# A change to a kernel

A Trainium2 kernel in raw Bass. Each change is traced through the code before it is run; then its result is given, and at the end why.

## The inputs

From the reference program:

~~~python
D_MODEL = 1024
BATCH = 1
SEQ = 256
DEPTH = 1
PLE_DIM = 256
D_POOL = 512
POOL_WINDOWS = (2, 4, 8, 16)
N_POOL_GROUPS = len(POOL_WINDOWS)
POOL_GROUP = D_POOL // N_POOL_GROUPS
D_ATTN = D_MODEL - D_POOL
N_HEADS = 8
HEAD_DIM = D_ATTN // N_HEADS
MOBA_BLOCK = 256
MOBA_TOPK = 3
Q_CHUNK = 32
NUM_BUCKETS = 32
MAX_DISTANCE = 128
D_FF = 2816
CONV_WIDTH = 3
EPS = 1e-6
D_IN = D_POOL + 3 * D_ATTN
DEPTH_2 = 2
CONV_WIDTH_2 = 512
CONV_K = 3
SWA_HEADS = 8
SWA_KV_HEADS = 2
SWA_HEAD_DIM = 64
WINDOW = 128
SWA_BLOCK = 128
GLA_HEADS = 4
GLA_DK = 64
GLA_DV = 128
GLA_GATE_RANK = 16
GLA_GATE_TAU = 16.0
GLA_CHUNK = 64
MLA_HEADS = 4
MLA_Q_RANK = 256
MLA_KV_RANK = 128
MLA_NOPE = 64
MLA_ROPE = 32
MLA_V = 128
MLA_BLOCK = 128
ROPE_THETA = 10000.0
D_FF_2 = ((-(-8 * D_MODEL // 3) + 255) // 256) * 256
ALPHA = (2.0 * DEPTH_2) ** 0.25
BETA = (8.0 * DEPTH_2) ** -0.25
LN_EPS = 1e-5
RMS_EPS = 1e-6
N_EVEN = (DEPTH_2 + 1) // 2
N_ODD = DEPTH_2 // 2
EVEN_IN = sum(EVEN_SPLITS)
def setup_inputs(seed=0):
    out = dict(first_inputs(seed))
    for name, value in second_inputs(seed + 1).items():
        if name != "x":
            out[name + "_2"] = value
    return out
def setup_inputs(seed=0):
    import zlib
    import numpy as np
    out = dict(_drawn_inputs(seed))
    spreads = {}
    factors = {'conv_b': 3.52,
     'ev_sinks_2': 8.0,
     'od_gla_w_gate_2': 3.902,
     'od_gla_b_gate_2': 8.0,
     'od_gla_norm_g_2': 8.0,
     'od_mla_q_norm_g_2': 8.0,
     'od_mla_kv_norm_g_2': 8.0}
    for name, (base, spread) in spreads.items():
        noise = np.random.default_rng([zlib.crc32(name.encode()), seed]).standard_normal(out[name].shape)
        drawn = base * np.exp(spread * noise) if base else spread * noise
        out[name] = __import__('jax').numpy.asarray(drawn.astype(out[name].dtype))
    for name, factor in factors.items():
        out[name] = (out[name] * factor).astype(out[name].dtype)
    return out
~~~

## The kernel

This version passes the check below. Parts that the changes do not touch are left out, as marked.

~~~python
from contextlib import ExitStack
import math
import numpy as np
import concourse.bass as bass
from concourse import mybir
F32 = mybir.dt.float32
F32R = mybir.dt.float32r
U8 = mybir.dt.uint8
ALU = mybir.AluOpType
ACT = mybir.ActivationFunctionType
AX_X = mybir.AxisListType.X
P = 128
SEQ = 256
D = 1024
NCH = D // P
PLE = 256
HEADS, DH = 8, 64
# ... lines 18 to 20 left out
RMS_EPS, LN_EPS = 1e-6, 1e-5
BUCKETS, MAX_DISTANCE = 32, 128
GLA_H, GLA_CHUNK, GLA_TAU = 4, 64, 16.0
MLA_H, MLA_QK = 4, 96
NEG, LOWEST = -1e30, -3e38
UNIT = 1024
SLOTS = 6
# ... lines 28 to 39 left out
def centred(u):
    for first in (U_EV_OUT, U_OD_OUT):
        if first <= u < first + 8:
            return True
    for first in (U_FFN2, U_FFN3):
# ... lines 45 to 57 left out
class Cursor:
# ... lines 59 to 65 left out
    def leave(self, turns):
        assert self.n - self.start == self.per, (self.n, self.start, self.per)
        self.n, self.turn = self.start + self.per * turns, None
class Chain:
    def __init__(self, eng, sem):
        self.eng, self.sem, self.count = eng, sem, Cursor()
    def done(self, ins):
        self.count.n += 1
        return ins.then_inc(self.sem, 1)
    def settle(self):
        self.eng.wait_ge(self.sem, self.count.at())
def build(nc, d, out):
    with ExitStack() as ctx:
        def sb(name, shape, dt=F32):
            return ctx.enter_context(nc.sbuf_tensor(name, shape, dt))
        def sem(name):
            return ctx.enter_context(nc.semaphore(name))
        raw = sb("raw", [P, SLOTS, UNIT])
        w_hi = sb("w_hi", [P, SLOTS, UNIT], F32R)
        w_lo = sb("w_lo", [P, SLOTS, UNIT], F32R)
# ... lines 86 to 89 left out
        mix_hi = sb("mix_hi", [P, NCH, SEQ], F32R)
        mix_lo = sb("mix_lo", [P, NCH, SEQ], F32R)
        y = sb("y", [P, NCH, SEQ])
        sq = sb("sq", [P, NCH, SEQ])
        proj = sb("proj", [P, 16, SEQ])
        vtok = sb("vtok", [P, 2, 512])
        rinv = sb("rinv", [P, 512])
# ... lines 97 to 102 stand in the diff
        pair_stat = sb("pair_stat", [P, 2, 16])
        work = sb("work", [P, 17, SEQ])
        row_mean = sb("row_mean", [P, SLOTS])
        shift_col = sb("shift_col", [P, 4])
        x_sum = sb("x_sum", [P, 4, SEQ])
        vec = sb("vec", [P, N_VEC])
        ident = sb("ident", [P, P])
# ... lines 110 to 119 left out
        ps = ctx.enter_context(nc.psum_tensor("ps", [P, 8, 512], F32))
# ... lines 121 to 129 left out
        h_hi, h_lo = mix_hi[:, 0:2, :], mix_lo[:, 0:2, :]
        p_hi, p_lo = mix_hi[:, 2:4, :], mix_lo[:, 2:4, :]
# ... lines 132 to 138 left out
        key_query = proj[:, 4:8, :].rearrange("p a t -> p (a t)")
        faded = [flat[:, 3072:4096], proj[:, 12:16, :].rearrange("p a t -> p (a t)")]
        wide = bias[:, :, :].rearrange("p a b -> p (a b)")
        mq = wide[:, 0:1024].rearrange("p (h t) -> p h t", h=4)
# ... lines 143 to 164 stand in the diff
        def chunk(b, c):
            return ps[:, b, c * SEQ:c * SEQ + SEQ]
        def acc(c):
            return chunk(c // 2, c % 2)
        def pair(t, i):
            return t[:, 2 * i:2 * i + 2, :]
        def bank2(b):
            return ps[:, b, :].rearrange("p (c t) -> p c t", c=2)
        def vcol(name, c, n=1):
            at = VEC[name] + c
            return vec[:, at:at + n]
        def fp(ap):
            return ap.bitcast(F32)
        def over(ap, n):
            return ap.unsqueeze(1).to_broadcast([ap.shape[0], n, ap.shape[1]])
# ... lines 180 to 189 left out
        def _(sp):
            sp.dma_start(vec[:], d["vec"]).then_inc(S["vec_loaded"], 16)
            sp.dma_start(pair(x, 0), pair(d["x"], 0)).then_inc(x_loaded[0], 16)
            sp.dma_start(raw[:, 0, :], d["stream"][0]).then_inc(raw_loaded[0], 16)
            for i in range(1, 4):
                sp.dma_start(pair(x, i), pair(d["x"], i)).then_inc(x_loaded[i], 16)
# ... lines 196 to 207 left out
            for i in range(4):
                sp.wait_ge(S["result_ready"], i + 1)
                sp.dma_start(pair(out, i), pair(x, i)).then_inc(S["out_stored"], 16)
            sp.wait_ge(S["out_stored"], 64)
# ... lines 212 to 215 left out
        def _(pool):
            own = Chain(pool, S["x_own"])
            def chained(ins):
                own.done(ins)
                own.settle()
            def inverse_root(i):
# ... lines 222 to 236 stand in the diff
            pool.memset(minus_half[:], -0.5).then_inc(S["pool_const"], 1)
            pool.memset(pad_b[:, :, 0:16], 0.0).then_inc(S["pool_const"], 1)
            pool.memset(pad_c[:, :, 0:16], 0.0).then_inc(S["pool_const"], 1)
            pool.memset(u_pad[:, :, 0:16], 0.0).then_inc(S["pool_const"], 1)
            inverse_root(0)
# ... lines 242 to 253 left out
            def sum_x(j=None):
# ... lines 255 to 258 left out
                pool.tensor_tensor(x_sum[:, 0, :], x_sum[:, 0, :], x_sum[:, 1, :], ALU.add).then_inc(S["x_summed"], 1)
# ... lines 260 to 264 left out
            def normed_x(gain, shift, layer, scaled, j):
                pool.wait_ge(S["rinv_copied"], scaled)
# ... lines 267 to 270 left out
                for c in range(NCH):
                    chunk_passed(j + 6 + c)
                    pool.tensor_scalar(x[:, c, :], sq[:, c, :], vcol(gain, layer * 8 + c),
                                       vcol(shift, layer * 8 + c), ALU.mult, ALU.add).then_inc(S["x_normed"], 1)
                norms[0] += 1
# ... lines 276 to 302 stand in the diff
            def take():
                pe.wait_ge(S["split_done"], unit.at(1))
                return unit.n % SLOTS
            def given(last):
                last.then_inc(S["units_done"], 1)
                unit.n += 1
            def three(o, wh, wl, xh, xl, start, stop, **kw):
                pe.matmul(o, wh, xh, start=start, stop=False, **kw)
                pe.matmul(o, wh, xl, start=False, stop=False, **kw)
                return pe.matmul(o, wl, xh, start=False, stop=stop, **kw)
            def first_chunks(o, p, operand, hi=op_hi, lo=op_lo):
                slots = (unit.n % SLOTS, (unit.n + 1) % SLOTS)
                for part in (((0,), (1,)) if operand == 0 else ((0, 1),)):
                    pe.wait_ge(S["split_done"], unit.at(part[-1] + 1))
                    for k in range(NCH):
                        if k % 2 == 0:
                            pe.wait_ge(S["norm_hi"], 4 * operand + k // 2 + 1)
                        w = slice(k * P, k * P + P)
                        for i in part:
                            s, dst = slots[i], (o, p)[i]
                            pe.matmul(dst, w_hi[:, s, w], hi[:, k, :], start=k == 0, stop=False)
                            pe.matmul(dst, w_lo[:, s, w], hi[:, k, :], start=False, stop=False)
                for k in range(NCH):
                    if k % 2 == 0:
                        pe.wait_ge(S["operand_ready"], 4 * operand + k // 2 + 1)
                    w = slice(k * P, k * P + P)
                    m = [pe.matmul(dst, w_hi[:, s, w], lo[:, k, :], start=False, stop=k == NCH - 1)
                         for dst, s in zip((o, p), slots)]
                for last in m:
                    given(last)
            def out_chunk(o, hi=op_hi, lo=op_lo):
                s = take()
                for k in range(NCH):
# ... lines 336 to 346 stand in the diff
                if half != 0:
                    given(m)
            def token_unit(n, xh, xl, k0, kn, last, s=None, col=0, banks=(4, 5)):
                s = take()
# ... lines 351 to 365 left out
            def token_means(b, cols):
                parts = [(col, w, src) for col, w, chunks in cols for src in chunks]
                for i, (col, w, src) in enumerate(parts):
                    src = src() if callable(src) else src
# ... lines 370 to 372 left out
                m.then_inc(S["stat_done"], 1)
            def square_mean(b):
                def src(c):
                    if c % 4 == 0:
                        sums[0] += 1
                        pe.wait_ge(S["sq_summed"], sums[0])
                    return sq[:, c, :]
                token_means(b, [(0, 0, [lambda c=c: src(c) for c in (0, 1, 4)])])
            sums = [0]
            def spread(places):
                spreads[0] += 1
                pe.wait_ge(S["tok_rinv_ready"], spreads[0])
                for i, (col, b, at) in enumerate(places):
                    m = pe.matmul(bank(b, at, P), tok_rinv[:, col:col + 1].to_broadcast([P, P]), ident[:],
# ... lines 387 to 395 stand in the diff
                    out_chunk(bank(4 + 2 * c, 0, n), hi, lo)
# ... lines 397 to 403 stand in the diff
                square_mean(0)
                out_chunk(bank(6, 0, n), hi, lo)
                spread([(0, 0, SEQ), (1, 0, SEQ + P)])
                out_chunk(bank(7, 0, n), hi, lo)
                pe.wait_ge(S["rinv_copied"], scaled)
                down(0, j + 1, first=True)
                up(0)
                down(1, j + 2)
                up(1)
                turns = NFF // 2 - 3
                with pe.Fori(0, turns) as i:
                    unit.enter(i, 6)
                    down(0, i * 2 + (j + 3))
                    up(0)
                    down(1, i * 2 + (j + 4))
                    up(1)
                    unit.leave(turns)
                down(0, j + NFF - 3)
                up(0)
                if shifted:
                    pe.wait_ge(S["h_ready"], j + NFF - 2)
                    mean_of_x(chunk(6, 0))
                down(1, j + NFF - 2)
                if shifted:
                    pe.wait_ge(S["x_mean_copied"], x_means[0])
                up(1)
                down(0, j + NFF - 1)
                down(1, j + NFF, last=True)
                hidden.n += NFF
# ... lines 433 to 440 left out
            def pair_turn(g, mixed):
                pe.wait_ge(S["pair_scaled"], g + 1)
                pe.wait_ge(S["mix_ready"], mixed)
# ... lines 444 to 447 left out
            def pair_values(g, v):
                pe.wait_ge(S["pair_copied"], g + 1)
                rows, t = (slice(0, 64), slice(64, 128)), pair_probT[:, g % 2]
                for e in range(2):
                    pe.matmul(ps[rows[e], 6, 384:512], v(e, 0), t[:, e, 0:P], start=True, stop=True, skip_group_check=True)
                for e in range(2):
                    pe.matmul(ps[rows[e], 7, 384:512], v(e, 0), t[:, e, P:SEQ], start=True, stop=False, skip_group_check=True)
                for e in range(2):
# ... lines 456 to 461 stand in the diff
            for c in range(12):
                if c >= 4:
                    pe.wait_ge(S["evac"], EV_IN + c - 3)
                if c == 0:
# ... lines 466 to 480 left out
            for i in range(4):
                if i == 3:
                    pe.wait_ge(S["evac"], EV_IN + 12)
                    moba_scores(0)
                token_unit(512, op_hi, op_lo, 2 * i, 2, i == 3, banks=(6, 7))
                if i == 1:
                    pe.wait_ge(S["late_loaded"], 16 * len(late_consts))
                    pe.wait_ge(S["pooled"], 1)
                    pe.wait_ge(S["evac"], EV_IN + 10)
                    for g in range(4):
# ... lines 491 to 531 stand in the diff
                if c == 0:
                    first_chunks(chunk(0, 0), chunk(1, 0), 3)
                elif c > 1:
                    out_chunk(chunk(c % 4, 0))
# ... lines 536 to 541 left out
            pe.wait_ge(S["evac"], EV_EVEN + 17)
            swa_scores(0)
            pe.wait_ge(S["evac"], EV_EVEN + 18)
# ... lines 545 to 551 left out
            pe.wait_ge(S["evac"], EV_EVEN + 19)
# ... lines 553 to 572 left out
            first, second = slice(0, 64), slice(64, 128)
# ... lines 574 to 698 left out
            def gla_filler(c, mixed, half=None):
                pe.wait_ge(S["mix_ready"], mixed)
# ... lines 701 to 716 left out
            pe.wait_ge(S["mix_ready"], 22)
            mla_values(1)
            mix_filler(5, 22)
            mix_filler(6, 24)
            mix_filler(7, 24)
# ... lines 722 to 728 stand in the diff
            own = Chain(act, S["act_step"])
            unit, split, head_count, hidden = (Cursor() for _ in range(4))
            def split_hi():
                s, turn = split.n % SLOTS, split.n // SLOTS
                act.wait_ge(raw_loaded[s], 16 * turn + 16 if split.turn is None else split.turn * 16 + (16 * turn + 16))
                if split.turn is not None or split.n >= SLOTS:
                    act.wait_ge(S["units_done"], split.at(1 - SLOTS))
                if centred(split.n):
                    own.done(act.activation(w_hi[:, s, :], raw[:, s, :], ACT.Copy, scale=-1.0 / D,
                                            accum_out=row_mean[:, s:s + 1]))
# ... lines 739 to 750 left out
            def acc_complete(b):
                if b < 3:
                    accs[0] += 1
                    act.wait_ge(S["acc_done"], accs[0])
                else:
                    unit_done()
# ... lines 757 to 762 stand in the diff
                    if gain is None:
                        m = act.activation(pair(op_hi, i), pair(src, i), ACT.Copy)
                    else:
# ... lines 766 to 772 stand in the diff
            def normed_operand(gain, shift, layer):
                accs[0] += 3
                act.wait_ge(S["units_done"], unit.at(-2))
                act.activation(op_hi_wide[:, :, SEQ:], vcol(shift, layer * 8, 8).unsqueeze(2).to_broadcast([P, NCH, 2]),
                               ACT.Copy).then_inc(S["shift_hi"], 1)
                for i in range(4):
                    act.wait_ge(S["z_ready"], ln[0] * 4 + i + 1)
                    for c in (2 * i, 2 * i + 1):
                        m = act.activation(op_hi[:, c, :], y[:, c, :], ACT.Copy, scale=vcol(gain, layer * 8 + c))
                    m.then_inc(S["norm_hi"], 1)
# ... lines 783 to 786 left out
            def copy_mean(n, b=6):
                act.wait_ge(S["x_mean"], n)
                act.activation(x_mean_sb, chunk(b, 0), ACT.Copy).then_inc(S["x_mean_copied"], 1)
            def copy_out(dst, src, func=ACT.Copy, scale=1.0):
                act.activation(dst, src, func, scale=scale).then_inc(S["evac"], 1)
# ... lines 792 to 802 left out
            def pair_copy(g):
# ... lines 804 to 806 left out
                act.activation(pair_probT[:, g % 2], ps[:, 6:8, 0:384], ACT.Copy).then_inc(S["pair_copied"], 1)
# ... lines 808 to 825 left out
            def feed_forward(convolve, late=0, mean=0):
                j0 = hidden.n
                def hidden_chunk(c, j):
                    for part in range(2):
                        step(ahead=not skip[0])
                        skip[0] -= skip[0] > 0
                    act.wait_ge(S["conv_done"], j + (j0 + 1))
                    if convolve:
                        m = act.activation(gate[:, c, :], conv[:, c, :], ACT.Gelu_apprx_tanh)
                    else:
                        m = act.activation(gate[:, c, :], gate_n[:, c, :], ACT.Silu, bias=shift_col[:, c:c + 1])
                    m.then_inc(S["gate_act"], 1)
                skip = [late]
                hidden_chunk(0, 0)
                hidden_chunk(1, 1)
                step()
                hidden_chunk(0, 2)
                step()
                hidden_chunk(1, 3)
                turns = NFF // 2 - 3
                per = sum(centred(split.n + i) for i in range(6))
                with act.Fori(0, turns) as i:
                    unit.enter(i, 6)
                    split.enter(i, 6)
                    own.count.enter(i, per)
                    step()
                    hidden_chunk(0, i * 2 + 4)
                    step()
                    hidden_chunk(1, i * 2 + 5)
                    unit.leave(turns)
                    split.leave(turns)
                    own.count.leave(turns)
                step()
                hidden_chunk(0, NFF - 2)
                if mean:
                    copy_mean(mean)
                step()
                hidden_chunk(1, NFF - 1)
                step(ahead=not late)
                step(ahead=not late)
                hidden.n = j0 + NFF
# ... lines 867 to 871 left out
            for i in range(4):
# ... lines 873 to 875 left out
                m.then_inc(S["norm_hi"], 1)
# ... lines 877 to 886 left out
                        act.dma_start(ap, d[name]).then_inc(S["late_loaded"], 16)
            v_units = unit.n
            def moba_values_ready():
                act.wait_ge(S["units_done"], v_units)
# ... lines 891 to 913 stand in the diff
                unit_done()
                copy_out(proj[:, c, :] if c < 16 else (swa_k, swa_v)[c - 16], chunk(c % 4, 0),
                         scale=DH ** -0.5 if 12 <= c < 16 else 1.0)
                if c == 9:
# ... lines 918 to 925 left out
            def fade(i):
# ... lines 927 to 929 left out
                act.activation(gee[:, i % 2, :], bank(6 + i % 2), ACT.Exp, scale=1.0 / GLA_TAU).then_inc(S["fade"], 1)
            for c in range(10):
# ... lines 932 to 939 left out
                if c == 4:
                    for i in range(4):
                        act.wait_ge(S["x_scaled"], i + 1)
                        for k in (2 * i, 2 * i + 1):
                            act.activation(x[:, k, :], sq[:, k, :], ACT.Identity, bias=vcol("ln_ffn_b", k),
                                           scale=vcol("ln_ffn_g", k)).then_inc(S["x_normed"], 1)
# ... lines 946 to 951 left out
                if c == 7:
                    for i in range(4):
                        act.wait_ge(S["x_normed"], 8 + 2 * i + 2)
                        act.activation(pair(mix_hi, i), pair(x, i), ACT.Copy).then_inc(S["vop_hi"], 1)
                if c == 8:
                    act.wait_ge(S["evac"], EV_ODD + 8)
                    own.done(act.activation(sq[:, 4:6, :], proj[:, 0:2, :], ACT.Square))
                    act.activation(sq[:, 6, :], proj[:, 3, :], ACT.Square).then_inc(S["mla_sq"], 1)
# ... lines 960 to 964 left out
            act.activation(op_hi[:, 4:7, :], y[:, 0:3, :], ACT.Copy).then_inc(S["mla_hi"], 1)
# ... lines 966 to 974 left out
            for b in range(2):
                m = act.activation(mq[0:64, 2 * b:2 * b + 2, :], ps[0:64, b, :].rearrange("p (c t) -> p c t", c=2), ACT.Copy,
                                   scale=MLA_QK ** -0.5)
            m.then_inc(S["mla_evac"], 1)
            act.wait_ge(S["evac"], EV_ODD + 10)
# ... lines 980 to 983 left out
            for a in range(2):
                act.activation(pair(sq, a), bank2(2 + a), ACT.Square).then_inc(S["gla_sq"], 1)
# ... lines 986 to 988 left out
            for i in range(2):
                step()
                unit_done()
                act.activation(proj[:, 10 + i, :], chunk(7 - i, 0), ACT.Silu).then_inc(S["gr_done"], 1)
# ... lines 993 to 1012 left out
            for i in range(4):
                act.wait_ge(S["z_ready"], ln[0] * 4 + i + 1)
                squares(i, pair(y, i))
            for i in range(4):
                act.wait_ge(S["scaled"], i + 1)
                for c in (2 * i, 2 * i + 1):
                    m = act.activation(x[:, c, :], sq[:, c, :], ACT.Identity, bias=vcol("ln_ffn_b", 8 + c))
                m.then_inc(S["result_ready"], 1)
            assert unit.n == UNITS and split.n == UNITS, (unit.n, split.n)
        @block.vector
# ... lines 1023 to 1029 stand in the diff
                if centred(split.n):
                    m = dve.scalar_tensor_tensor(w_lo[:, s, :], raw[:, s, :], row_mean[:, s:s + 1], fp(w_hi[:, s, :]),
                                                 ALU.add, ALU.subtract)
                else:
                    m = dve.tensor_tensor(w_lo[:, s, :], raw[:, s, :], fp(w_hi[:, s, :]), ALU.subtract)
# ... lines 1035 to 1042 left out
            def chained(ins):
                own.done(ins)
                own.settle()
            def acc_complete(b):
                if b < 3:
                    accs[0] += 1
                    dve.wait_ge(S["acc_done"], accs[0])
                else:
                    unit_done()
            accs = [0]
            def sum_squares(half):
                i = 2 * half
                sq_seen[0] += 2
                dve.wait_ge(S["sq_ready"], sq_seen[0])
                m = dve.tensor_tensor(pair(sq, i), pair(sq, i), pair(sq, i + 1), ALU.add)
                if half:
                    chained(m)
# ... lines 1060 to 1077 stand in the diff
                if callable(src):
                    for c in (2 * i, 2 * i + 1):
                        m = src(c)
# ... lines 1081 to 1116 stand in the diff
            def layer_norm(gain, shift, layer, final=False):
                k = ln.n
                ln.n += 1
                if not final:
# ... lines 1121 to 1125 left out
                for b in range(4):
                    acc_complete(b)
                    dve.scalar_tensor_tensor(pair(y, b), pair(x, b), ALPHA, bank2(b), ALU.mult, ALU.add
                                             ).then_inc(S["z_ready"], 1)
                if final:
# ... lines 1131 to 1136 left out
                    dve.wait_ge(S["spread_done"], stats.n)
# ... lines 1138 to 1148 left out
            def put_mix(c, n, src, to_hi=mix_hi, to_lo=mix_lo):
                hi, lo = to_hi[:, c:c + n, :], to_lo[:, c:c + n, :]
                chained(dve.tensor_copy(hi, src))
                dve.tensor_tensor(lo, src, fp(hi), ALU.subtract).then_inc(S["mix_ready"], n)
# ... lines 1153 to 1157 left out
            def pair_shift(g, tile, sink):
# ... lines 1159 to 1162 left out
                for b, cols in enumerate((slice(0, P), slice(P, 384))):
                    for e in range(2):
                        i = 2 * b + e
                        m = dve.tensor_tensor_reduce(pair_logit[:, r, e, cols], ps[:, 4 + e, cols], tile[:, e, cols], 1.0,
                                                     vcol("sinks", g % 4 + 4 * e) if sink else LOWEST, ALU.add, ALU.max,
                                                     accum_out=pair_stat[:, r, i:i + 1])
# ... lines 1169 to 1193 left out
            def pair_mix(g, turned):
# ... lines 1195 to 1197 left out
                src = ps[:, 6:8, 384:512][:, :, ::-1] if turned else ps[:, 6:8, 384:512]
                chained(dve.tensor_copy(hi, src))
                dve.tensor_tensor(lo, src, fp(hi), ALU.subtract).then_inc(S["mix_ready"], 1)
# ... lines 1201 to 1219 left out
                step()
            def copy_rinv(b):
                rinvs[0] += 1
                dve.wait_ge(S["spread_done"], stats.n)
# ... lines 1224 to 1231 stand in the diff
                copy_rinv(0)
            def split_p():
                dve.wait_ge(S["p_hi_done"], 1)
                dve.tensor_tensor(p_lo, pt[:], fp(p_hi), ALU.subtract).then_inc(S["p_split"], 1)
            def feed_forward(convolve, late=0):
                j0 = hidden.n
                skip = [late]
                def wcol(at, j):
                    return vec[:, bass.ds(j + (VEC["conv_w"] + at), 1)] if not isinstance(j, int) else \
                        vec[:, j + VEC["conv_w"] + at:j + VEC["conv_w"] + at + 1]
# ... lines 1242 to 1248 stand in the diff
                            skip[0] -= skip[0] > 0
                        if part == 0:
                            unit_done()
                            g = gate_n[:, c, :]
                            if convolve:
# ... lines 1254 to 1258 left out
                                dve.scalar_tensor_tensor(conv[:, c, 2:], g[:, 0:SEQ - 2], wcol(0, j), conv[:, c, 2:],
                                                         ALU.mult, ALU.add).then_inc(S["conv_done"], 1)
# ... lines 1261 to 1303 left out
            for i in range(4):
# ... lines 1305 to 1309 left out
                m.then_inc(S["operand_ready"], 1)
# ... lines 1311 to 1316 left out
            for c in range(16):
                step()
                if c == 0:
# ... lines 1320 to 1323 left out
                    dve.wait_ge(S["spread_done"], 1)
                    chained(dve.tensor_copy(rinv[:, 0:SEQ], chunk(6, 1)))
                if 4 <= c < 8:
# ... lines 1327 to 1329 left out
                    dve.scalar_tensor_tensor(q_out[:, :, ::-1], q_in, DH ** -0.5, q_rinv, ALU.mult, ALU.mult
                                             ).then_inc(S["evac"], 1)
                elif c < 12:
                    unit_done()
                    dve.tensor_tensor(u_pad[:, c, 16:] if c < 4 else proj[:, c, :], chunk(c % 4, 0), rinv[:, 0:SEQ],
                                      ALU.mult).then_inc(S["evac"], 1)
                if c == 5:
                    dve.wait_ge(S["evac"], EV_IN + 4)
# ... lines 1338 to 1354 left out
                if c == 14:
                    dve.wait_ge(S["pool_mixed"], 1)
                    for g in range(4):
                        src = chunk(g // 2, g % 2)
                        chained(dve.tensor_scalar(mix_hi[:, g, :], src, vcol("pool_scale", g), None, ALU.mult))
                        dve.scalar_tensor_tensor(mix_lo[:, g, :], src, vcol("pool_scale", g), fp(mix_hi[:, g, :]),
                                                 ALU.mult, ALU.subtract).then_inc(S["mix_ready"], 1)
# ... lines 1362 to 1376 stand in the diff
            for i in range(4):
                lo_piece(i, x)
            for c in range(18):
                step()
                if c == 12:
                    dve.wait_ge(S["evac"], EV_EVEN + 12)
# ... lines 1383 to 1498 left out
            turned, scale = sq[lo_q, 4:8, :], MLA_QK ** -0.5
# ... lines 1500 to 1602 left out
def constants():
# ... lines 1604 to 1606 left out
    half = BUCKETS // 2
# ... lines 1608 to 1658 left out
~~~

## The check

Each version is built for the chip and then run in the instruction-level simulator with its race detector on. The run must end, and the outputs must be finite and agree with the reference within bounds. A version can fail by a data race, a semaphore race, a deadlock, NaN or inf, wrong values, a read of memory that it has not written, or a refusal by the build. The simulator fills memory that was never written with NaN and refuses most reads of bytes that still belong to an earlier tile.

## Change 1, to the kernel above

~~~diff
--- before.py
+++ after.py
@@ -97,6 +97,9 @@
         tok_var = sb("tok_var", [P, 8])
         tok_rinv = sb("tok_rinv", [P, 8])
         tok_ffn = sb("tok_ffn", [P, 2])
+        row_sq = sb("row_sq", [P, 4])
+        row_var = sb("row_var", [P, 2])
+        row_root = sb("row_root", [P, 2])
         first = sb("first", [P, 1])
         minus_half = sb("minus_half", [P, 8])
         bias = sb("bias", [P, HEADS, 384])
@@ -143,22 +146,24 @@
         mk = wide[:, 1024:2048].rearrange("p (h t) -> p h t", h=4)
         mv = wide[:, 2048:3072].rearrange("p (t n) -> p t n", t=2)
         swa_k, swa_v = y[:, 0, :], y[:, 1, :]
+        y_tok = y[:, :, :].rearrange("p a b -> p (a b)").rearrange("p (t n) -> p t n", t=2)
         gla_o = proj[:, 12:16, :].rearrange("p (a c) t -> p a (c t)", a=2)
         names = """vec_loaded consts_loaded late_loaded pool_const table_ready table_copied table_stored bias_loaded
             pair_scored pair_read pair_shift pair_exp pair_scaled pair_turned pair_copied pair_summed v_turned
             split_hi_done split_done units_done sq_ready sq_summed mean_done
-            stat_done var_ready tok_rinv_ready spread_done x_ready norm_hi operand_ready acc_free z_ready centred evac
+            stat_done var_ready tok_rinv_ready spread_done x_ready norm_hi operand_ready z_ready centred evac
+            row_sq_ready row_var_ready row_root_ready rows_dve rows_act rows_turned
             pooled pool_mixed mix_ready conv_done gate_act h_ready scaled
             p_hi_done p_split sig_done gate_z softplus_done gate_summed span_done fade faded faded_cleared
             level_done level_kept v_copied gla_out gla_sq gla_copied gla_normed gr_done
             mla_sq mla_normed rinv_ready mla_hi mla_split rope_done mla_evac
             shift_hi x_own x_scaled x_normed x_summed x_mean x_mean_copied x_centred vop_hi vop_lo
-            act_step dve_step result_ready acc_done pool_step rinv_copied out_stored""".split()
+            act_step dve_step result_ready acc_done rinv_copied out_stored""".split()
         S = {n: sem(n) for n in names}
         raw_loaded = [sem(f"raw_loaded_{s}") for s in range(SLOTS)]
         EV_IN, EV_EVEN, EV_ODD = 0, 14, 14 + 19
         x_loaded = [sem(f"x_loaded_{i}") for i in range(4)]
-        STATISTICS = (2, 2, 2, 2, 2, 2, 4, 8, 2, 2)
+        STATISTICS = (2, 2, 2, 2, 4, 8, 2, 2)
         x_mean_sb = x_sum[:, 1, :]
         def bank(b, a=0, n=512):
             return ps[:, b, a:a + n]
@@ -222,15 +227,12 @@
                 n = STATISTICS[i]
                 pool.wait_ge(S["var_ready"], i + 1)
                 m = pool.tensor_tensor(tok_rinv[:, 0:n], tok_var[:, 0:n], minus_half[:, 0:n], ALU.pow)
-                if i == 2:
-                    m.then_inc(S["pool_step"], 1)
-                    pool.wait_ge(S["pool_step"], 1)
-                    m = pool.tensor_copy(tok_ffn[:], tok_rinv[:, 0:2])
-                if i == 3:
-                    m.then_inc(S["pool_step"], 1)
-                    pool.wait_ge(S["pool_step"], 2)
-                    m = pool.tensor_tensor(tok_rinv[:, 0:2], tok_rinv[:, 0:2], tok_ffn[:], ALU.mult)
                 m.then_inc(S["tok_rinv_ready"], 1)
+            def row_roots(n):
+                for t in range(2):
+                    pool.wait_ge(S["row_var_ready"], 2 * n + t + 1)
+                    pool.tensor_tensor(row_root[:, t:t + 1], row_var[:, t:t + 1], minus_half[:, 0:1], ALU.pow
+                                       ).then_inc(S["row_root_ready"], 1)
             pool.memset(mean_w[:, 0, :], 1.0 / D).then_inc(S["pool_const"], 1)
             pool.memset(mean_w[:, 1, :], 1.0 / 256).then_inc(S["pool_const"], 1)
             pool.memset(mean_w[:, 2, :], 1.0 / 128).then_inc(S["pool_const"], 1)
@@ -276,27 +278,28 @@
                 pool.wait_ge(S["x_normed"], 8 * norms[0])
                 sum_x(j + 14)
             norms = [0]
-            for i in range(1, 4):
-                inverse_root(i)
+            row_roots(0)
+            inverse_root(1)
+            row_roots(1)
             pool.wait_ge(S["operand_ready"], 16)
             sum_x()
             centre_x(1)
-            inverse_root(4)
+            inverse_root(2)
             normed_x("ln_mix_g", "ln_mix_b", 0, 2, NFF)
             centre_x(2)
             pool.memset(faded[0], 0.0).then_inc(S["faded_cleared"], 1)
-            inverse_root(5)
+            inverse_root(3)
             norms[0] += 1
             pool.wait_ge(S["x_normed"], 8 * norms[0])
             sum_x()
-            inverse_root(6)
+            inverse_root(4)
             pool.wait_ge(S["vop_lo"], 4)
             centre_x(3)
-            inverse_root(7)
-            inverse_root(8)
+            inverse_root(5)
+            inverse_root(6)
             normed_x("ln_mix_g", "ln_mix_b", 1, 4, 2 * NFF)
             centre_x(4)
-            inverse_root(9)
+            inverse_root(7)
         @block.tensor
         def _(pe):
             unit, sq_count, hidden, head_count = Cursor(), Cursor(), Cursor(), Cursor()
@@ -336,11 +339,36 @@
                     w = slice(k * P, k * P + P)
                     m = three(o, w_hi[:, s, w], w_lo[:, s, w], hi[:, k, :], lo[:, k, :], k == 0, k == NCH - 1)
                 given(m)
-            def in_chunk(xh, xl, first, last, by_bank=True, half=None):
+            def row_chunk(xh, xl, first, last, half=None):
+                s = take()
+                for t in range(2) if half is None else (half,):
+                    a, b = xh[:, t * P:t * P + P], xl[:, t * P:t * P + P]
+                    for f in range(2):
+                        n = slice(f * 512, f * 512 + 512)
+                        pe.matmul(bank(2 * t + f), a, w_hi[:, s, n], start=first, stop=False)
+                        pe.matmul(bank(2 * t + f), a, w_lo[:, s, n], start=False, stop=False)
+                        m = pe.matmul(bank(2 * t + f), b, w_hi[:, s, n], start=False, stop=last)
+                        if last and t + f < 2:
+                            m.then_inc(S["acc_done"], 1)
+                if half != 0:
+                    given(m)
+            def turn_rows(n):
+                for f in range(2):
+                    for t in range(2):
+                        if f == 0 and t == 1:
+                            pe.wait_ge(S["rows_act"], n + 1)
+                        else:
+                            pe.wait_ge(S["rows_dve"], 3 * n + (2, 3)[f])
+                        for c in range(4 * f, 4 * f + 4):
+                            m = pe.transpose(ps[:, c // 2, c % 2 * SEQ + t * P:c % 2 * SEQ + t * P + P],
+                                             y_tok[:, t, c * P:c * P + P], ident[:])
+                            if t and c % 2:
+                                m.then_inc(S["rows_turned"], 1)
+            def in_chunk(xh, xl, first, last, by_bank=True, half=None, base=0):
                 s = take()
                 for c in range(NCH) if half is None else range(4 * half, 4 * half + 4):
                     w = slice(c * P, c * P + P)
-                    m = three(acc(c), w_hi[:, s, w], w_lo[:, s, w], xh, xl, first and c % 2 == 0, last,
+                    m = three(chunk(base + c // 2, c % 2), w_hi[:, s, w], w_lo[:, s, w], xh, xl, first and c % 2 == 0, last,
                               skip_group_check=True)
                     if last and by_bank and c in (1, 3, 5):
                         m.then_inc(S["acc_done"], 1)
@@ -387,9 +415,6 @@
                                   start=True, stop=True)
                 m.then_inc(S["spread_done"], 1)
             spreads = [0]
-            def mean_square(b):
-                square_mean(b)
-                spread([(0, b, SEQ), (1, b, SEQ + P)])
             def feed_forward(operand, free, scaled, shifted=True):
                 hi, lo, n = (op_hi_wide, op_lo_wide, SEQ + 2) if shifted else (op_hi, op_lo, SEQ)
                 def up(c):
@@ -397,7 +422,7 @@
                     out_chunk(bank(5 + 2 * c, 0, n), hi, lo)
                 def down(c, j, first=False, last=False):
                     pe.wait_ge(S["h_ready"], j)
-                    in_chunk(h_hi[:, c, :], h_lo[:, c, :], first, last)
+                    (in_chunk if shifted else row_chunk)(h_hi[:, c, :], h_lo[:, c, :], first, last)
                 j = hidden.n
                 first_chunks(bank(4, 0, n), bank(5, 0, n), operand, hi, lo)
                 pe.wait_ge(S[free[0]], free[1])
@@ -456,6 +481,9 @@
                     m = pe.matmul(ps[rows[e], 7, 384:512], v(e, 1), t[:, e, SEQ:384], start=False, stop=True,
                                   skip_group_check=True)
                 m.then_inc(S["pair_summed"], 1)
+            def row_filler(c, mixed, half=None):
+                pe.wait_ge(S["mix_ready"], mixed)
+                row_chunk(mix_hi[:, c, :], mix_lo[:, c, :], c == 0, c == 7, half=half)
             def mix_filler(c, mixed, half=None):
                 pe.wait_ge(S["mix_ready"], mixed)
                 in_chunk(mix_hi[:, c, :], mix_lo[:, c, :], c == 0, c == 7, half=half)
@@ -491,41 +519,41 @@
                         m = pe.matmul(chunk(g // 2, g % 2), wpool[:, g, :], proj[:, g, :], start=True, stop=True)
                     m.then_inc(S["pool_mixed"], 1)
             moba_scores(1)
-            mix_filler(0, 4)
+            row_filler(0, 4)
             pe.wait_ge(S["evac"], EV_IN + 14)
             pair_turn(0, 4)
             moba_scores(2)
-            mix_filler(1, 4)
+            row_filler(1, 4)
             moba_values(0)
-            mix_filler(2, 4)
+            row_filler(2, 4)
             pair_turn(1, 5)
             moba_scores(3)
-            mix_filler(3, 4)
+            row_filler(3, 4)
             moba_values(1)
-            mix_filler(4, 5, 0)
+            row_filler(4, 5, 0)
             pair_turn(2, 6)
-            mix_filler(4, 5, 1)
+            row_filler(4, 5, 1)
             moba_values(2)
-            mix_filler(5, 6)
+            row_filler(5, 6)
             pair_turn(3, 7)
-            mix_filler(6, 7, 0)
+            row_filler(6, 7, 0)
             moba_values(3)
-            mix_filler(6, 7, 1)
-            mix_filler(7, 8)
-            mean_square(7)
-            feed_forward(1, ("acc_free", 1), 1, shifted=False)
-            mean_square(7)
-            pe.wait_ge(S["acc_free"], 2)
+            row_filler(6, 7, 1)
+            row_filler(7, 8)
+            turn_rows(0)
+            feed_forward(1, ("x_ready", 4), 1, shifted=False)
             pe.wait_ge(S["p_split"], 1)
-            for c in range(2):
-                in_chunk(p_hi[:, c, :], p_lo[:, c, :], c == 0, c == 1, by_bank=False)
+            in_chunk(p_hi[:, 0, :], p_lo[:, 0, :], True, False, base=4)
+            turn_rows(1)
+            in_chunk(p_hi[:, 1, :], p_lo[:, 1, :], False, True, by_bank=False, base=4)
+            pe.wait_ge(S["x_ready"], 8)
             for c in range(NCH):
                 if c >= 4:
                     pe.wait_ge(S["sig_done"], c - 3)
                 if c == 0:
-                    first_chunks(chunk(5, 0), chunk(6, 0), 2)
+                    first_chunks(chunk(0, 0), chunk(1, 0), 2)
                 elif c > 1:
-                    out_chunk(chunk(4 + (c + 1) % 4, 0))
+                    out_chunk(chunk(c % 4, 0))
             for c in range(18):
                 if c >= 4:
                     pe.wait_ge(S["evac"], EV_EVEN + c - 3)
@@ -722,7 +750,8 @@
             pe.wait_ge(S["x_mean_copied"], 3)
             feed_forward(6, ("z_ready", 12), 4)
             pe.wait_ge(S["z_ready"], 16)
-            mean_square(7)
+            square_mean(7)
+            spread([(0, 7, SEQ), (1, 7, SEQ + P)])
             assert unit.n == UNITS
         @block.scalar
         def _(act):
@@ -757,6 +786,15 @@
             accs = [0]
             def squares(i, src):
                 act.activation(pair(sq, i), src, ACT.Square).then_inc(S["sq_ready"], 1)
+            def row_squares():
+                for b in range(4):
+                    acc_complete(b)
+                    act.activation(pair(sq, b), bank2(b), ACT.Square, scale=D ** -0.5, accum_out=row_sq[:, b:b + 1]
+                                   ).then_inc(S["row_sq_ready"], 1)
+            def scaled_row(n):
+                act.wait_ge(S["row_root_ready"], 2 * n + 2)
+                act.activation(y_tok[:, 1, 0:512], bank(2), ACT.Copy, scale=row_root[:, 1:2]
+                               ).then_inc(S["rows_act"], 1)
             def operand_hi(src, ready, gain=None):
                 for i in range(4):
                     act.wait_ge(S[ready], seen[ready] + i + 1)
@@ -766,7 +804,8 @@
                         for c in (2 * i, 2 * i + 1):
                             m = act.activation(op_hi[:, c, :], src[:, c, :], ACT.Copy, scale=vcol(gain, c))
                     m.then_inc(S["norm_hi"], 1)
-                    if gain is not None:
+                if gain is not None:
+                    for i in range(4):
                         squares(i, pair(src, i))
                 seen[ready] += 4
             seen = {"x_ready": 0}
@@ -891,23 +930,21 @@
                 for t in range(2):
                     copy_out(vtok[:, t, :], bank(6 + t), scale=tok_rinv[:, t:t + 1])
             pair_attention(0, moba_values_ready)
-            for b in range(4):
-                acc_complete(b)
-                squares(b, bank2(b))
+            row_squares()
+            scaled_row(0)
             operand_hi(x, "x_ready", gain="g_ffn_pre")
             act.wait_ge(S["late_loaded"], 16 * len(late_consts))
             act.activation(p_hi, pt[:], ACT.Copy).then_inc(S["p_hi_done"], 1)
             feed_forward(True)
-            for b in range(4):
-                acc_complete(b)
-                squares(b, bank2(b))
+            row_squares()
+            scaled_row(1)
             operand_hi(x, "x_ready")
             step()
             step()
             for c in range(NCH):
                 step()
                 unit_done()
-                act.activation(sq[:, c, :], chunk(4 + (c + 1) % 4, 0), ACT.Sigmoid).then_inc(S["sig_done"], 1)
+                act.activation(sq[:, c, :], chunk(c % 4, 0), ACT.Sigmoid).then_inc(S["sig_done"], 1)
             operand_hi(x, "x_ready")
             for c in range(18):
                 step()
@@ -1023,7 +1060,7 @@
         def _(dve):
             own = Chain(dve, S["dve_step"])
             unit, split, stats, hidden, head_count, ln = (Cursor() for _ in range(6))
-            hi_n, means, acc_n = [0], [0], [0]
+            hi_n, means = [0], [0]
             def split_lo():
                 s = split.n % SLOTS
                 dve.wait_ge(S["split_hi_done"], split.at(1))
@@ -1060,18 +1097,13 @@
                     m = dve.tensor_tensor(sq[:, 4, :], sq[:, 4, :], sq[:, 5, :], ALU.add)
                 m.then_inc(S["sq_summed"], 1)
             sq_seen = [0]
-            def hand_statistic(b, eps, deferred=False):
+            def hand_statistic(b, eps):
                 n = STATISTICS[stats.n]
                 stats.n += 1
                 dve.wait_ge(S["stat_done"], stats.n)
                 if stats.n > 1:
                     dve.wait_ge(S["tok_rinv_ready"], stats.n - 1)
-                mean = bank(b, 0, n)
-                if deferred:
-                    chained(dve.tensor_tensor(tok_var[:, 0:n], mean, tok_ffn[:], ALU.mult))
-                    chained(dve.tensor_tensor(tok_var[:, 0:n], tok_var[:, 0:n], tok_ffn[:], ALU.mult))
-                    mean = tok_var[:, 0:n]
-                dve.tensor_scalar(tok_var[:, 0:n], mean, eps, None, ALU.add).then_inc(S["var_ready"], 1)
+                dve.tensor_scalar(tok_var[:, 0:n], bank(b, 0, n), eps, None, ALU.add).then_inc(S["var_ready"], 1)
             def lo_piece(i, src):
                 hi_n[0] += 1
                 dve.wait_ge(S["norm_hi"], hi_n[0])
@@ -1081,36 +1113,31 @@
                 else:
                     m = dve.tensor_tensor(pair(op_lo, i), pair(src, i), fp(pair(op_hi, i)), ALU.subtract)
                 m.then_inc(S["operand_ready"], 1)
-            def with_lo(piece, src):
+            def post_norm(n, gain, eps, operand=None):
+                def variance(t):
+                    dve.wait_ge(S["row_sq_ready"], 4 * n + 2 * t + 2)
+                    dve.tensor_scalar(row_var[:, t:t + 1], row_sq[:, 2 * t:2 * t + 1], row_sq[:, 2 * t + 1:2 * t + 2],
+                                      eps(t), ALU.add, ALU.add).then_inc(S["row_var_ready"], 1)
+                def scaled_row(t, f):
+                    dve.wait_ge(S["row_root_ready"], 2 * n + t + 1)
+                    dve.tensor_scalar(y_tok[:, t, f * 512:f * 512 + 512], bank(2 * t + f), row_root[:, t:t + 1], None,
+                                      ALU.mult).then_inc(S["rows_dve"], 1)
+                accs[0] += 3
+                variance(0)
+                variance(1)
+                scaled_row(0, 0)
+                scaled_row(0, 1)
+                scaled_row(1, 1)
                 for i in range(4):
-                    piece(i)
-                    if i:
-                        lo_piece(i - 1, src)
-                lo_piece(3, src)
-            def post_norm(gain, operand=None, deferred=False):
-                def leave(b):
-                    for c in (2 * b, 2 * b + 1):
-                        m = dve.tensor_scalar(y[:, c, :], acc(c), vcol(gain, c), None, ALU.mult)
-                    return m
-                accs[0] += 3
-                sum_squares(0)
-                own.done(leave(0))
-                sum_squares(1)
-                for b in (1, 2):
-                    own.done(leave(b))
-                hand_statistic(7, RMS_EPS, deferred)
-                leave(3).then_inc(S["acc_free"], 1)
-                acc_n[0] += 1
-                dve.wait_ge(S["acc_free"], acc_n[0])
-                dve.wait_ge(S["spread_done"], stats.n)
-                r = over(chunk(7, 1), 2)
-                def piece(i):
-                    chained(dve.tensor_tensor(pair(y, i), pair(y, i), r, ALU.mult))
-                    dve.tensor_tensor(pair(x, i), pair(x, i), pair(y, i), ALU.add).then_inc(S["x_ready"], 1)
+                    dve.wait_ge(S["rows_turned"], 4 * n + i + 1)
+                    for c in (2 * i, 2 * i + 1):
+                        m = dve.scalar_tensor_tensor(x[:, c, :], acc(c), vcol(gain, c), x[:, c, :], ALU.mult, ALU.add)
+                    m.then_inc(S["x_ready"], 1)
                 def rest_of_gained(c):
                     return dve.scalar_tensor_tensor(op_lo[:, c, :], x[:, c, :], vcol(operand, c), fp(op_hi[:, c, :]),
                                                     ALU.mult, ALU.subtract)
-                with_lo(piece, rest_of_gained if operand else x)
+                for i in range(4):
+                    lo_piece(i, rest_of_gained if operand else x)
                 if operand:
                     sum_squares(0)
                     sum_squares(1)
@@ -1224,8 +1251,11 @@
                 dve.tensor_copy(rinv[:, 0:SEQ], chunk(b, 1)).then_inc(S["rinv_copied"], 1)
                 dve.wait_ge(S["rinv_copied"], rinvs[0])
             rinvs = [0]
-            def operand_scale(eps, skip):
+            def operand_scale(eps, skip, convolve):
                 hand_statistic(0, eps)
+                if convolve:
+                    dve.wait_ge(S["var_ready"], stats.n)
+                    own.done(dve.tensor_scalar(tok_ffn[:], tok_var[:, 0:2], eps, None, ALU.mult))
                 for part in range(2):
                     step(ahead=not skip[0])
                     skip[0] -= skip[0] > 0
@@ -1242,7 +1272,7 @@
                 def hidden_chunk(c, j):
                     begins = isinstance(j, int) and j == 0
                     if begins:
-                        operand_scale(RMS_EPS if convolve else LN_EPS, skip)
+                        operand_scale(RMS_EPS if convolve else LN_EPS, skip, convolve)
                     for part in range(2):
                         if not begins:
                             step(ahead=not skip[0])
@@ -1362,15 +1392,16 @@
             dve.wait_ge(S["bias_loaded"], 32)
             pair_shift(0, bias[:, 0:2, :], False)
             pair_attention(0, lambda p: bias[:, 2 * p:2 * p + 2, :], turned=True)
-            post_norm("g_mix_post", operand="g_ffn_pre")
+            post_norm(0, "g_mix_post", lambda t: RMS_EPS, operand="g_ffn_pre")
             feed_forward(True)
-            post_norm("g_ffn_post", deferred=True)
+            own.settle()
+            post_norm(1, "g_ffn_post", lambda t: tok_ffn[:, t:t + 1])
             step()
             step()
             for c in range(NCH):
                 step()
                 dve.wait_ge(S["sig_done"], c + 1)
-                chained(dve.tensor_tensor(sq[:, c, :], sq[:, c, :], acc(c), ALU.mult))
+                chained(dve.tensor_tensor(sq[:, c, :], sq[:, c, :], chunk(4 + c // 2, c % 2), ALU.mult))
                 m = dve.tensor_tensor(x[:, c, :], x[:, c, :], sq[:, c, :], ALU.add)
                 if c % 2:
                     m.then_inc(S["x_ready"], 1)
~~~

### Trace

1. Hunks in order.
 - New tiles `row_sq` [P,4], `row_var` [P,2], `row_root` [P,2].
 - Alias `y_tok` over `y`. Semaphores `acc_free` and `pool_step` go; six `row*` ones come. `STATISTICS` loses two 2s.
 - Pool: `inverse_root` loses its i==2/i==3 cases; `row_roots` is added; calls are renumbered 1..7.
 - PE: `row_chunk`, `turn_rows`, `row_filler` added; `in_chunk` gets `base`; `mean_square` removed; the unshifted `down` uses `row_chunk`; p products move to banks 4-7, gate outputs to banks 0-3.
 - ACT: `row_squares`, `scaled_row`; squares follow all four pieces in `operand_hi`; the sigmoid reads `chunk(c % 4, 0)`.
 - DVE: `post_norm` rewritten, `tok_ffn` made in `operand_scale`, gate product reads `chunk(4 + c // 2, c % 2)`.

2. Row product. `pe.matmul(bank(2 * t + f), a, w_hi[:, s, n], ...)` uses a [128,128] stationary slice of tokens and 512 moving columns, so one full bank of tokens by features. Does each bank's group start and stop once? Chunk 0 has first=True, so the first matmul in each bank starts; chunk 7's third has stop=True. Groups sit in separate banks 0-3, so no start clears another's bits. In `(4,5,0)` and `(4,5,1)`, half 0 skips `given` and half 1 takes the same slot, then gives once. The FFN loop runs 8 turns of 6 units with 6 slots, so slots stay static. Closed.

3. `acc_done`: `t + f < 2` fires at (0,0), (0,1), (1,0): three per phase, in bank order 0, 1, 2. ACT `acc_complete` waits those three and then `unit_done()` for bank 3. DVE still adds 3 to its own `accs`. Counts agree.

4. Statistics chain, n=0. ACT raises `row_sq_ready` 1..4 for banks 0..3. `variance(0)` waits 2 and reads columns 0 and 1; `variance(1)` waits 4 and reads columns 2 and 3. The square of x·D^-0.5 summed over two 512-column halves is the mean square. Pool waits `row_var_ready` 1, 2 and raises `row_root_ready` 1, 2. For n=1 the thresholds are 6, 8; 3, 4; and 3, 4. Each column is written before its first read. Reuse at n=1 is ordered: ACT had waited root 2 before writing `row_sq` again, and Pool's new write waits on DVE variances that follow ACT's new squares, hence follow ACT's old `scaled_row`.

5. Operands: `tensor_scalar` with two [P,1] fp32 scalars, or one and an immediate, is within the Trainium skill's VectorE page on scalar operands (equal dtypes). Pool `pow` touches SBUF only. ACT's scale is a [P,1] column. The STT that updates x has only `acc(c)` in PSUM, so the one-PSUM-input limit of the PSUM page holds. The three tiles hold 32 bytes of data per partition; the full total cannot be formed from the printed lines.

6. Turning rows. Does a transpose overwrite a bank still being read? DVE reads banks 0, 1, 3 with `rows_dve` 1, 2, 3; ACT reads bank 2 with `rows_act` 1. f=0,t=0 waits `rows_dve` 2: banks 0 and 1 are scaled, and their squares ended earlier through the root chain. f=0,t=1 waits `rows_act` 1, so `y_tok[:,1,0:512]` exists and bank 2 is free. f=1 waits `rows_dve` 3, so bank 3 is free. For n=1 the waits are 5, 2, 6. DVE may read bank 3 while PE writes 0 or 1, and ACT may read 2 meanwhile: different banks. Closed.

7. Layout: block (t,c) of features c·128 goes to bank c//2 at column (c%2)·256 + t·128, which is `acc(c)` with tokens at t·128. `rows_turned` rises at t=1 for c=1, 3, 5, 7; DVE waits 4n+i+1 before reading bank i, both t halves being complete because t=0 came first. PE then writes only later banks. Four packed transposes in one bank accumulate nothing, which the PSUM page of the Trainium skill allows. fp32 in and out keeps each element at its place.

8. Deferred eps. Is `tok_ffn` the right quantity? The unscaled output f should be scaled by r, giving r·f/sqrt(r²m+eps) = f/sqrt(m+eps/r²), and 1/r² is `tok_var` after eps was added. So eps·`tok_var` is right. DVE waits `var_ready` before reading its own `tok_var`, and `own.settle()` precedes the second `post_norm`. The write occurs at j==0, outside the loop.

9. Statistic indices: the two removed `hand_statistic` calls pair with two removed `square_mean`/`spread` calls and two table entries. The 4 and 8 move from 6, 7 to 4, 5, and Pool calls 0..7 match eight entries. `sum_squares` and `sq_ready` lose the same two groups: ACT now raises `row_sq_ready` there. The final square mean and spread remain written out.

10. `("x_ready", 4)` replaces `acc_free`: the fourth increment follows the last read of bank 3, so `square_mean(0)` in bank 0 and `down` in 0-3 are safe. ACT moving its squares after the four hi pieces cannot block: `lo_piece` needs only `norm_hi`, and `sum_squares` comes after.

11. Possible cycle: PE runs p chunk 0 before `turn_rows(1)`. Is that unit split before `post_norm(1)` ends, since the explicit `step()` calls follow it? `step` is left out. Evidence from printed order: at the FFN start DVE calls `hand_statistic(0)` before its steps, yet that statistic needs PE to finish `first_chunks`, which takes two FFN units. So splitting runs at least two units ahead. ACT makes 44 + 22 = 66 steps for 66 FFN units, so the lead is kept, and p chunk 0 needs a lead of one. Chunk 1 comes after `turn_rows(1)`, when DVE can go on.

12. The other wait there is `p_split`. The main DVE sequence prints no `split_p` between the second `post_norm` and the gate loop, so its call lies earlier, in left-out lines of `feed_forward` at the likeliest. `p_hi` itself is made before ACT's FFN. No cycle shows.

13. p banks 4-7: `down(1, j + NFF)` waited for the last `h_ready`, so the up/gate banks had been consumed. p0 starts the banks, transposes touch 0-3 only, p1 accumulates. Gate outputs wait `x_ready` 8, then use banks 0-3 with `sig_done` c-3: c=4 waits for sigmoid 0, c=7 for sigmoid 3. DVE's p read is behind `sig_done`, which follows a later PE unit. The next `first_chunks(chunk(0,0), chunk(1,0), 3)` waits `norm_hi` 13, which ACT issues after all sigmoids; ACT is strict FIFO by the Trainium skill's TensorE page. Closed.

14. `y`: the n=1 rewrite by DVE follows its wait on `rows_turned` 4; ACT's follows `row_root_ready` 4, which follows that. Later `swa_k`/`swa_v` writes come after operand 3. Whether removed names such as `with_lo` survive in left-out lines is not visible.

15. No fault is found. The riskiest new access is the transpose into banks 0-3 while they are drained, closed by `pe.wait_ge(S["rows_dve"], 3 * n + (2, 3)[f])` with `rows_act`; next is p chunk 0 ahead of `turn_rows(1)`, closed by the split lead. The forecast is a pass, with residual risk in the unseen `step` and remaining names.

Verdict before the run: it passes the check (chance of passing: 84 in 100).

### Result

The version passed the check.

## Why change 1 passed

A near version failed with a data race:

~~~text
PsumBankConflict: PSUM bank conflict (core 0): PE WRITE(ps) and the earlier DVE READ(ps) both use PSUM bank 1, partitions 0-31, and nothing orders them: the earlier instruction is DVE instruction #135 and engine PE is only synchronized with DVE instructions through #134.
[cut]
~~~

From that version to this one:

~~~diff
--- before.py
+++ after.py
@@ -152,5 +152,5 @@
             pair_scored pair_read pair_shift pair_exp pair_scaled pair_turned pair_copied pair_summed v_turned
             split_hi_done split_done units_done sq_ready sq_summed mean_done
-            stat_done var_ready tok_rinv_ready spread_done x_ready norm_hi operand_ready acc_free z_ready centred evac
+            stat_done var_ready tok_rinv_ready spread_done x_ready norm_hi operand_ready z_ready centred evac
             row_sq_ready row_var_ready row_root_ready rows_dve rows_act rows_turned
             pooled pool_mixed mix_ready conv_done gate_act h_ready scaled
@@ -359,5 +359,5 @@
                             pe.wait_ge(S["rows_act"], n + 1)
                         else:
-                            pe.wait_ge(S["rows_dve"], 3 * n + (1, 3)[f])
+                            pe.wait_ge(S["rows_dve"], 3 * n + (2, 3)[f])
                         for c in range(4 * f, 4 * f + 4):
                             m = pe.transpose(ps[:, c // 2, c % 2 * SEQ + t * P:c % 2 * SEQ + t * P + P],
@@ -1061,5 +1061,5 @@
             own = Chain(dve, S["dve_step"])
             unit, split, stats, hidden, head_count, ln = (Cursor() for _ in range(6))
-            hi_n, means, acc_n = [0], [0], [0]
+            hi_n, means = [0], [0]
             def split_lo():
                 s = split.n % SLOTS
@@ -1123,4 +1123,5 @@
                     dve.tensor_scalar(y_tok[:, t, f * 512:f * 512 + 512], bank(2 * t + f), row_root[:, t:t + 1], None,
                                       ALU.mult).then_inc(S["rows_dve"], 1)
+                accs[0] += 3
                 variance(0)
                 variance(1)
@@ -1254,5 +1255,6 @@
                 hand_statistic(0, eps)
                 if convolve:
-                    own.done(dve.tensor_scalar(tok_ffn[:], bank(0, 0, 2), eps, eps, ALU.add, ALU.mult))
+                    dve.wait_ge(S["var_ready"], stats.n)
+                    own.done(dve.tensor_scalar(tok_ffn[:], tok_var[:, 0:2], eps, None, ALU.mult))
                 for part in range(2):
                     step(ahead=not skip[0])
~~~

The easiest place to break is `turn_rows`, which writes transposes into banks 0-3 while DVE and ACT still drain them. Its first block (f=0, t=0) covers c=0..3. The target `ps[:, c // 2, ...]` makes that banks 0 and 1, although the data read come only from what `scaled_row(0, 0)` wrote.

DVE drains bank 0 with `scaled_row(0, 0)`, raising `rows_dve` to 1, and bank 1 with `scaled_row(0, 1)`, raising it to 2. The wait `3 * n + (2, 3)[f]` therefore covers both banks.

The near version waited for `(1, 3)[f]`: at n=0 only the bank 0 read was ordered before c=2 and c=3 wrote bank 1. Its message fits: PE writes bank 1, DVE instruction #135 reads it, and PE is synchronized only through #134. Likely #134 is `scaled_row(0, 0)` and #135 is `scaled_row(0, 1)`.

Bank 2 is held by `rows_act` at f=0, t=1 and bank 3 by `rows_dve` 3. The rule that two engines must not touch one bank and quadrant unordered is in the PSUM page and in the message.

The trace in hindsight. The forecast was right. Step 6 decided it: it counts `rows_dve` 2 as meaning banks 0 and 1 are both scaled, the very order that the near version lacked. Recounted, its n=1 waits "5, 2, 6", the 66 FFN units and steps of step 11, and the `norm_hi` 13 of step 13 hold.



Step 11 inferred the split lead with `step` left out, step 12 guessed where `split_p` is called, and step 14 left removed names open. The pass settles these for the simulator: no deadlock and no missing name. A chip run is not run.

To carry over. When transposes go back into PSUM banks that other engines are draining, list the banks each block writes as well as the data it reads, and check that the wait counts the last drain of every one of them.
